# A change to a kernel

A Trainium2 kernel in raw Bass. Each change is traced through the code before it is run; then its result is given, and at the end why.

## The inputs

From the reference program:

~~~python
D_MODEL = 1024
BATCH = 1
SEQ = 512
DEPTH = 1
D_MIX = D_MODEL
D_LRU = D_MIX // 2
D_CONV = D_MIX - D_LRU
LRU_HEADS = 8
LRU_HEAD_DIM = D_LRU // LRU_HEADS
LRU_CONV_WIDTH = 4
LRU_C = 8.0
LRU_A_MIN = 0.9
LRU_A_MAX = 0.999
CONV_GROUPS = 8
CONV_GROUP_DIM = D_CONV // CONV_GROUPS
CONF_KERNEL = 31
PEER_HEADS = 8
PEER_N_KEYS = 128
PEER_N_EXPERTS = PEER_N_KEYS ** 2
PEER_D_QUERY = 256
PEER_HALF = PEER_D_QUERY // 2
PEER_TOPK = 16
PEER_BLOCK = 128
EPS = 1e-6
DEPTH_2 = 2
N_A_LAYERS = (DEPTH_2 + 1) // 2
N_B_LAYERS = DEPTH_2 - N_A_LAYERS
HEAD_DIM = 64
N_HEADS = D_MODEL // HEAD_DIM
N_KV = 4
GQA_R = N_HEADS // N_KV
KV_DIM = N_KV * HEAD_DIM
NUM_BUCKETS = 32
MAX_DISTANCE = 2048
CMP_BLOCK = 32
CMP_STRIDE = 16
CMP_HIDDEN = 256
SEL_BLOCK = 64
SEL_TOPN = 8
SEL_Q_CHUNK = 16
FORCE_BONUS = 100.0
WIN = 256
BAND_BLOCK = 128
DILATIONS = ((128, 1), (512, 4), (2048, 16))
N_DIL = len(DILATIONS)
FFN_HIDDEN = -(-8 * D_MODEL // (3 * 256)) * 256
RMS_EPS = 1e-6
def setup_inputs(seed=0):
    out = dict(first_inputs(seed))
    for name, value in second_inputs(seed + 1).items():
        if name != "x":
            out[name + "_2"] = value
    return out
def setup_inputs(seed=0):
    import zlib
    import numpy as np
    out = dict(_drawn_inputs(seed))
    spreads = {}
    factors = {'lru_b_rg': 6.112,
     'lru_b_ig': 5.395,
     'beta_lru': 2.999,
     'beta_conv': 2.772,
     'a_b_gate_2': 3.275,
     'a_pe_k_2': 8.0,
     'kv_norm_2': 4.103}
    for name, (base, spread) in spreads.items():
        noise = np.random.default_rng([zlib.crc32(name.encode()), seed]).standard_normal(out[name].shape)
        drawn = base * np.exp(spread * noise) if base else spread * noise
        out[name] = __import__('jax').numpy.asarray(drawn.astype(out[name].dtype))
    for name, factor in factors.items():
        out[name] = (out[name] * factor).astype(out[name].dtype)
    return out
~~~

## The kernel

This version passes the check below. Parts that the changes do not touch are left out, as marked.

~~~python
from contextlib import ExitStack
import numpy as np
import concourse.bass as bass
from concourse import mybir
P = 128
ALU = mybir.AluOpType
ACT = mybir.ActivationFunctionType
F32 = mybir.dt.float32
F32R = mybir.dt.float32r
I32 = mybir.dt.int32
U32 = mybir.dt.uint32
AX_X = mybir.AxisListType.X
T = 512
TT = T // P
D = 1024
# ... lines 16 to 20 left out
PH, NKEY, TOPK = 8, 128, 16
SLOTS = PH * TOPK
HP = 2 * PH
NH, DH, NKV = 16, 64, 4
GR = NH // NKV
FK = 2816 // P
NBUCKET = 32
NCMP = (T - 32) // 16 + 1
CMP_POS = 32
# ... lines 30 to 59 left out
FIRST_UNIT, FIRST_TILE = {}, {}
# ... lines 61 to 65 left out
ARENA = 32000
# ... lines 67 to 70 left out
IN_ORDER = (8, 9, 10, 11, 14, 15, 18, 19, 12, 13, 16, 17) + tuple(range(8))
IN_UNITS = len(IN_ORDER)
DIAGS = 4
POOL_TAPS = (15, 15, 12, 4)
PRODS = 4
HALF_ROWS = 2048
# ... lines 77 to 82 left out
class Steps:
    def __init__(self, eng, sem):
        self.eng, self.sem, self.base, self.k = eng, sem, 0, 0
    def do(self, ins):
        ins.then_inc(self.sem, 1)
# ... lines 88 to 98 left out
        self.before = self.s.base, self.s.k
# ... lines 100 to 107 left out
def program(nc, t):
    with ExitStack() as ctx:
        def sb(name, shape, dtype=F32):
            return ctx.enter_context(nc.sbuf_tensor(name, shape, dtype))
        def sem(name):
            return ctx.enter_context(nc.semaphore(name))
        ps = ctx.enter_context(nc.psum_tensor("ps", [P, 8, 512], F32))
# ... lines 115 to 141 left out
        class Region:
            def __init__(self, at=0):
                self.at = at
            def take(self, *shape):
                size = int(np.prod(shape))
                ap = arena[:, self.at:self.at + size]
                self.at += size
                assert self.at <= ARENA, self.at
                names = "abcd"[:len(shape)]
                if len(shape) > 1:
                    ap = ap.rearrange(f"p ({' '.join(names)}) -> p {' '.join(names)}",
                                      **dict(zip(names[:-1], shape[:-1])))
                return ap
# ... lines 155 to 181 left out
        low = e.take(4, 2 * D)
        qT = low[:, 3, :].rearrange("p (a b) -> p a b", b=T)
        q_first = low[:, 3, :].rearrange("p (a b) -> p a b", b=P)
        skT = e.take(HP, NKEY)
        s_all = e.take(TT, HP * NKEY)
# ... lines 187 to 189 left out
        uvrow = [(low[:, 0, :], low[:, 1, :]), (low[:, 2, :], mid[:, 0, :]), (mid[:, 1, :], mid[:, 2, :]),
                 (mid[:, 3, :], mid[:, 4, :]), (skT.rearrange("p a b -> p (a b)"), low[:, 3, :]),
# ... lines 192 to 197 left out
        hot = arena[:, e.at - 2 * TOPK * TOPK:e.at].rearrange("p (a b c) -> p a b c", a=2, b=TOPK)
# ... lines 199 to 206 left out
        proj = a.take(20, T)
        vtok = a.take(2, TT, 256)
        hg = a.take(2, 2, 2, 2 * NCMP)
        kcmp = a.take(2, NCMP)
        vcmp = a.take(256)
        gateA = a.take(TT, 3 * NH)
# ... lines 213 to 219 stand in the diff
        in_early = [early.take(T - P) for _ in range(15)]
        in_early += [Region(ARENA - (T - P)).take(T - P)] + [ring[:, j, D:D + T - P] for j in range(RING)]
# ... lines 222 to 232 stand in the diff
        attn = sq
        f = Region()
        scaled, silu, gated = f.take(2, T), f.take(2, T), f.take(2, T)
        sums_f = arena[:, 0:3 * T].rearrange("p (a b) -> p a b", a=3)
        sums_a = sq[:, 2:6, :]
        def rounded(name, at, *shape):
            assert at % 32 == 0
            return nc.alloc_sbuf_tensor_at(name, [P, *shape], F32R, offset=at)
        n_hi, n_lo = rounded("n_hi", n_at, DK, T), rounded("n_lo", sq_at, DK, T)
        at = [arena_at + 4 * f.at + 4 * x for x in (0, FK * T)] + [arena_at + 4 * (ARENA - 11 * P * x) for x in (4, 2)]
        assert f.at + 2 * FK * T <= ARENA - 4 * 11 * P and a.at <= ARENA - 4 * 11 * P
        hid_hi, hid_lo = rounded("hid_hi", at[0], FK, T), rounded("hid_lo", at[1], FK, T)
        w_hi, w_lo = rounded("w_hi", at[2], 2, 11 * P), rounded("w_lo", at[3], 2, 11 * P)
        b = Region()
        qB, kvB, vtokB = b.take(24, T), b.take(12, T), b.take(3, TT, 256)
        ptB = b.take(2, 20 * P)
        pB = Pieces([b.take(2 * 1280), b.take(2 * 1280), kvB.rearrange("p a b -> p (a b)")[:, 6 * T:6 * T + 2 * 1280]])
        mxB, denB, invB = b.take(3, 2, 4), b.take(3, 2), b.take(3, 2)
# ... lines 251 to 258 stand in the diff
        y_squared, conv_added, yb_ready, lru_added, yl_ready = (sem(x) for x in (
            "y_squared", "conv_added", "yb_ready", "lru_added", "yl_ready"))
        out_added, ffn_ready, tok_scaled = sem("out_added"), sem("ffn_ready"), sem("tok_scaled")
        half_done = sem("half_done")
        w_landed = [sem(f"w_landed{j}") for j in range(RING)]
        unit_done = sem("unit_done")
        tile_drained = sem("tile_drained")
# ... lines 266 to 274 left out
        rel_neg, row_ready, row_copied, rows_stored = sem("rel_neg"), sem("row_ready"), sem("row_copied"), sem("rows_stored")
# ... lines 276 to 318 left out
        def act_stage(act, name, feed=(), first=None, drain=None, unroll=False):
            _, units, kt = next(s for s in STREAM if s[0] == name)
            u0, rounds = FIRST_UNIT[name], units // RING
            def hi(i, no):
# ... lines 323 to 325 left out
                act.copy(w_hi[:, j % 2, 0:kt * P], ring[:, j, 0:kt * P]).then_inc(split_hi, 1)
# ... lines 327 to 360 left out
        def add_square(dve, name, k):
# ... lines 362 to 364 left out
            dve.tensor_tensor(sums_f[:, 0, :], sums_f[:, 0, :], sums_f[:, 1 + k % 2, :], ALU.add).then_inc(square_added, 1)
# ... lines 366 to 368 left out
        def take_root(act, name):
            act.wait_ge(mean_done, MEANS[name])
            act.activation(std[:, :], bank(4), ACT.Sqrt, bias=eps).then_inc(root_done, 1)
# ... lines 372 to 411 left out
        def add_residual(dve, name, ks=range(DK)):
            kt = next(s for s in STREAM if s[0] == name)[2]
            per, tiles = (2, 2) if kt == 11 else (1, RING)
            for k in ks:
                unit_full(dve, name, k // tiles, per * (k % tiles) + per - 1)
                dve.tensor_tensor(hs[k], bank(k % tiles), hs[k], ALU.add).then_inc(tile_drained, 1)
# ... lines 418 to 449 left out
        AU, AO = FIRST_UNIT["a_in"], FIRST_TILE["a_in"]
# ... lines 451 to 488 left out
        def peer_pe(pe):
# ... lines 490 to 518 left out
            def rest_scores(hd):
                pe.wait_ge(tile_drained, REST_O + 2 * hd + 2)
                pe.wait_ge(scores_drained, PH + 2 * hd)
                for tiles in ((1, 2), (3,)):
                    for tt in tiles:
                        for x in range(2):
                            at = 256 * (tt - tiles[0]) + P * x
# ... lines 526 to 566 left out
            def turn_sum(tt):
                for q in range(2):
# ... lines 569 to 571 left out
                    for j in range(4):
                        tr = pe.transpose(ps[:, 5 + q, P * j:P * j + P], acc[q][:, P * j:P * j + P], ident)
                    tr.then_inc(acc_turned, 1)
            def bias_row(c):
# ... lines 576 to 587 stand in the diff
                    pe.wait_ge(w_landed[p % RING], 16 * ((AU + p) // RING + 1))
                if p == 0:
                    pe.wait_ge(in_ready, k + 1)
                mm = pe.matmul(ps[:, p % 2, 0:EARLY], ring[:, p % RING, k * P:(k + 1) * P], n[:, k, 0:EARLY],
# ... lines 592 to 630 left out
        def early_add(dve, x):
# ... lines 632 to 638 left out
            dve.tensor_tensor(total, total, sums_a[:, 2 + which, 0:EARLY], ALU.add).then_inc(square_added, 1)
        def peer_act(act):
# ... lines 641 to 650 left out
            def token_root():
                act.wait_ge(mean_done, MEANS["tok"])
                act.activation(tok_std[:, :], ps[:, 1, 0:TT], ACT.Sqrt, bias=eps).then_inc(root_done, 1)
            def keep_first_query(hd):
                act.wait_ge(unit_done, QU + 2 * hd + 2)
                act.copy(q_first[:, 2 * hd:2 * hd + 2, :].rearrange("p a b -> p (a b)"),
                         ps[:, 2 + hd % 2, 0:2 * P]).then_inc(tile_drained, 2)
            def keep_first_scores(hd):
                act.wait_ge(scores_full, hd + 1)
                act.copy(s_all[:, 0, 256 * hd:256 * hd + 256], ps[:, 4 + hd % 2, 0:256]).then_inc(scores_drained, 1)
            def keep_rest_query(u):
                act.wait_ge(unit_done, REST_U + u + 1)
                act.wait_ge(scores_full, PH + 2 * max(0, u // 2 - 1))
                act.copy(qT[:, u % 4, 0:T - P], ps[:, 2 + u % 2, 0:T - P]).then_inc(tile_drained, 1)
            def keep_rest_scores(hd):
                act.wait_ge(scores_full, PH + 2 * hd + 1)
                act.copy(s_all[:, 1:3, 256 * hd:256 * hd + 256],
                         bank(4).rearrange("p (a b) -> p a b", a=2)).then_inc(scores_drained, 1)
                act.wait_ge(scores_full, PH + 2 * hd + 2)
                act.copy(s_all[:, 3, 256 * hd:256 * hd + 256], ps[:, 5, 0:256]).then_inc(scores_drained, 1)
            def keep_tokens():
                for q in range(2 * TT):
                    act.wait_ge(tok_turned, q + 1)
                    act.copy(ntok[:, q // 2, 512 * (q % 2):512 * (q % 2) + 512], bank(6 + q % 2)).then_inc(tok_copied, 1)
# ... lines 675 to 687 left out
            def gelu(no):
                p = pair_of(no)
                act.wait_ge(dots_ready, no + 1)
                tt = no // TILE_GROUPS
                act.activation(gel[:, p, :], dots[:, p, :], ACT.Gelu_apprx_tanh,
# ... lines 693 to 708 stand in the diff
                    if tt:
                        act.wait_ge(acc_turned, 2 * tt)
                    act.copy(acc[q], bank(2 * (tt % 2) + q)).then_inc(acc_ready, 1)
            def early_rhs(k):
                act.wait_ge(peer_added, 2 * (TT - 1))
                act.wait_ge(uv_used, last_use[5] + 1)
                act.activation(n[:, k, 0:EARLY], h[:, k, 0:EARLY], ACT.Copy,
# ... lines 716 to 721 stand in the diff
                hd, g = divmod(no, GROUPS)
                if no in (4, 6):
                    keep_first_scores(HEADS_FIRST + no // 2 - 2)
# ... lines 725 to 744 left out
        def retrieve(dve, step, tt, i):
            dve.wait_ge(scores_drained, i + 1 if tt == 0 else PH + 2 * (i + 1))
            step.do(dve.tensor_copy(scur.rearrange("p a b -> p (a b)"),
                                    s_all[:, tt, 2 * NKEY * i:2 * NKEY * i + 2 * NKEY]))
# ... lines 749 to 796 left out
            dve.scalar_tensor_tensor(out=expert_id[:, tt, TOPK * i:TOPK * i + TOPK],
                                     in0=pick[:, 0, :], scalar=float(NKEY), in1=pick[:, 1, :],
                                     op0=ALU.mult, op1=ALU.add).then_inc(ids_ready, 1)
# ... lines 800 to 810 left out
        def dot_products(dve, no):
            (tt, _), p = place_of(no), pair_of(no)
            dve.wait_ge(uv_landed[p], 16 * PAIR * landings[no][1])
            for r in range(PAIR):
                u = uvrow[p][r][:, 0:D]
                ins = dve.tensor_tensor_reduce(out=u, in0=u, in1=ntok[:, tt, :], scale=1.0, scalar=0.0, op0=ALU.mult,
                                               op1=ALU.add, accum_out=dots[:, p, r:r + 1])
            ins.then_inc(dots_ready, 1)
        def weights(dve, no):
# ... lines 820 to 823 left out
            for r in range(PAIR):
                ins = dve.tensor_scalar(diag[:, no % DIAGS, r, :], ident, gel[:, p, r:r + 1], gate[:, tt, slot + r:slot + r + 1],
                                        ALU.mult, ALU.mult)
            ins.then_inc(diag_ready, 1)
        def peer_dve(dve, step):
# ... lines 829 to 834 left out
            def add_sum(tt):
                for q in range(2):
                    dve.wait_ge(acc_turned, 2 * tt + q + 1)
                    part = h[:, 4 * q:4 * q + 4, P * tt:P * tt + P]
                    dve.tensor_tensor(part, ps[:, 5 + q, :].rearrange("p (a b) -> p a b", a=4), part,
                                      ALU.add).then_inc(peer_added, 1)
            for no in range(ALL_GROUPS):
# ... lines 842 to 850 left out
                if no == LATE_GROUPS:
                    dve.memset(relb[NBUCKET:NBUCKET + 1, :], NEG).then_inc(rel_neg, 1)
# ... lines 853 to 856 left out
        def peer_pool(pool):
            pool.wait_ge(ylru_ready, LK)
            pool.dma_start(skT, t["sub_keys"]).then_inc(sk_in, 16)
# ... lines 860 to 872 left out
            for no in range(ALL_GROUPS):
                gather(no)
                if no == WG_AT:
                    pool.dma_start(wg, t["a_gate"]).then_inc(wg_in, 16)
                    pool.dma_start(pe2, t["pe"]).then_inc(pe_in, 16)
                    pool.dma_start(w2, t["w2"]).then_inc(w2_in, 16)
                if no == WG_AT + GROUPS:
                    pool.wait_ge(wg_in, 16)
                    pool.wait_ge(in_gain_ready, 1)
                    pool.tensor_tensor(wg, wg, spread(in_gain[:, :], 3 * NH), ALU.mult).then_inc(wg_scaled, 1)
        silu_ready = {x: sem(f"silu_ready_{x}") for x in "ab"}
# ... lines 884 to 964 left out
        def branches(L, s, half):
# ... lines 966 to 968 left out
            rows, keys, cols = slice(lo, lo + 64), P * (qt + 1), slice(P * qt, P * qt + P)
            kv = slice(64 * g, 64 * g + 64)
            if L is LA:
                k0 = max(0, qt - 2)
                wide = keys - P * k0
# ... lines 974 to 982 left out
            wide = keys - P * k0
# ... lines 984 to 1068 left out
        def copy_chunk(copy, L, s, c, done):
# ... lines 1070 to 1072 left out
            if full:
                ins = copy(dst[:, 0:P * full], src[:, 0:P * full])
            if full < len(chunk):
                w = chunk[-1][1][1]
                ins = copy(dst[0:w, P * full:P * len(chunk)], src[0:w, P * full:P * len(chunk)])
            ins.then_inc(done, 1)
        def attn_dve(dve, step, L):
# ... lines 1080 to 1120 left out
            def scale(s):
                sides = [branches(L, s, half) for half in range(2)]
                dve.wait_ge(L.inv_ready, s + 1)
                if A:
                    for b in sides[0].values():
                        pr = L.p[:, s % 3, b.at:b.at + b.width]
                        ins = dve.tensor_scalar(pr, pr, L.inv[:, s % 3, 0, b.slot:b.slot + 1], None, ALU.mult)
                    b, by = sides[1]["sel"], L.inv[:, s % 3, 1, 1:2]
                else:
                    pr = L.p[:, s % 3, 0:sum(b.width for b in sides[0].values())]
                    ins = dve.tensor_scalar(pr, pr, L.inv[:, s % 3, 0:1], None, ALU.mult)
                    b, by = sides[1][2], L.inv[:, s % 3, 1:2]
                ins.then_inc(L.scaled, 1)
# ... lines 1134 to 1143 left out
        def attn_act(act, L):
            A = L is LA
            def exponentials(s):
# ... lines 1147 to 1151 left out
                for half in range(2):
                    if not A:
                        n_all = sum(b.width for b in sides[half].values())
                        pr = L.p[:, s % 3, 1280 * half:1280 * half + n_all]
                        ins = act.activation(pr, pr, ACT.Exp, bias=L.mx[:, s % 3, half, 3:4], scale=-1.0,
# ... lines 1157 to 1159 left out
                    for b in sides[half].values():
                        pr = L.p[:, s % 3, b.at:b.at + b.width]
                        ins = act.activation(pr, pr, ACT.Exp, bias=L.mx[:, s % 3, half, b.slot:b.slot + 1], scale=-1.0,
                                             accum_out=L.den[:, s % 3, half, b.slot:b.slot + 1])
                ins.then_inc(L.exp_done, 1)
# ... lines 1165 to 1181 left out
        def attn_pool(pool, L):
            for s in range(STEPS):
                pool.wait_ge(L.inv_ready, s + 1)
                side = branches(L, s, 1)
                if L is LA:
                    for b in (side["win"], side["cmp"]):
                        pr = L.p[:, s % 3, b.at:b.at + b.width]
                        ins = pool.tensor_scalar(pr, pr, L.inv[:, s % 3, 1, b.slot:b.slot + 1], None, ALU.mult)
                else:
                    pr = L.p[:, s % 3, 1280:1280 + side[0].width + side[1].width]
                    ins = pool.tensor_scalar(pr, pr, L.inv[:, s % 3, 1:2], None, ALU.mult)
                ins.then_inc(L.scaled_rest, 1)
        def attn_tables(sp, L):
# ... lines 1195 to 1197 left out
            for it in range(8):
                head, x = heads(it)[0], it % 2
                if it >= 2:
                    sp.wait_ge(L.bank_read, PER * TT * (it - 1))
                if L is LA:
                    sp.dma_start(tabA[:, x, :, 0:512], toeplitz(head, "sel", 512)).then_inc(L.tab_in[x], 16)
                    sp.dma_start(tabA[:, x, :, 512:896], toeplitz(head, "win", 384)).then_inc(L.tab_in[x], 16)
                else:
                    sp.dma_start(tabB0[x], toeplitz(head, "dil0", 256)).then_inc(L.tab_in[x], 16)
                    sp.dma_start(tabB[:, x, :, 0:512], toeplitz(head, "dil1", 512)).then_inc(L.tab_in[x], 16)
                    sp.dma_start(tabB[:, x, :, 512:1024], toeplitz(head, "dil2", 512)).then_inc(L.tab_in[x], 16)
        wg_in, w1_in, w2_in, pe_in, tcmp_in = (sem(x) for x in ("wg_in", "w1_in", "w2_in", "pe_in", "tcmp_in"))
        gl_ready, gl_biased, gate_ready, vt_turned, vt_copied, cin_ready, hc_ready, hg_ready, cmp_ready, cmp_copied = (
# ... lines 1211 to 1216 stand in the diff
                if q >= 2:
                    pe.wait_ge(copied, q - 1)
                for j in range(4):
                    tt, gp = 2 * tp + j // 2, j % 2
                    tr = pe.transpose(ps[:, banks[q % 2], P * j:P * j + P], src[:, first[x] + gp, P * tt:P * tt + P], ident)
# ... lines 1222 to 1238 left out
                for j in range(RING):
                    drain_unit(dve, name, dst, i, j, scale)
        IN_BANKS = (0, 1, 2, 3, 6)
# ... lines 1242 to 1249 stand in the diff
            pe.wait_ge(in_ready, DK + 1)
            pe.wait_ge(tile_drained, AO + IN_UNITS)
            for p in range(IN_UNITS):
                pe.wait_ge(w_landed[p % RING], 16 * ((AU + IN_UNITS + p) // RING + 1))
                for k in range(DK):
# ... lines 1255 to 1261 stand in the diff
            pe.wait_ge(tile_drained, AO + IN_UNITS + 1)
            for tt in range(TT):
                tr = pe.transpose(ps[:, 5, P * tt:P * tt + P], rstd[:, P * tt:P * tt + P], ident)
# ... lines 1265 to 1271 stand in the diff
                                       cin[:, kv, p, :], start=p == 0,
                                       stop=p == CMP_POS // 2 - 1)
                    mm.then_inc(hc_ready, 1)
            pe.wait_ge(tile_drained, AO + IN_UNITS + 12)
            turn_values(pe, proj, (14, 18), 2, vt_turned, vt_copied, (1, 2))
            pe.wait_ge(gl_biased, 1)
            pe.wait_ge(w2_in, 16)
            pe.wait_ge(hg_ready, 4)
            for half in range(2):
                for tile in range(2):
                    pe.matmul(ps[64 * half:64 * half + 64, 4, 0:62], w2[:, 0, tile, :], hg[:, 0, tile, half, :],
                              start=tile == 0, stop=tile == 1)
            for g in range(NKV):
                u, half = divmod(g, 2)
                for tile in range(2):
                    mm = pe.matmul(ps[0:NCMP, 5, 64 * g:64 * g + 64], hg[:, 1, tile, half, NCMP * u:NCMP * u + NCMP],
# ... lines 1288 to 1291 left out
            pe.matmul(ps[:, 7, 0:TT * 48], flip, gateA.rearrange("p a b -> p (a b)"), start=True,
                      stop=True).then_inc(gate_flipped, 1)
            pe.wait_ge(cmp_copied, 2)
            pe.wait_ge(tile_drained, AO + 2 * IN_UNITS)
# ... lines 1296 to 1298 left out
        def layer_a_act(act):
            act.wait_ge(square_added, 2 * DK - 2)
            act.wait_ge(peer_added, 2 * TT)
            act.activation(sums_a[:, 2:4, :].rearrange("p a b -> p (a b)").rearrange("p (k t) -> p k t", k=DK),
                           h[:, :, EARLY:T], ACT.Square).then_inc(square_ready, 1)
            act.wait_ge(mean_done, MEANS["a_mix"])
# ... lines 1305 to 1318 stand in the diff
            attn_act(act, LA)
        def layer_a_dve(dve, step):
            dve.wait_ge(peer_added, 2 * TT)
# ... lines 1322 to 1324 left out
            step.do(dve.tensor_reduce(sums_a[:, 0, EARLY:T], last.rearrange("p k t -> p t k"), AX_X, ALU.add))
# ... lines 1326 to 1328 left out
            dve.tensor_reduce(sums_a[:, 1, EARLY:T], last.rearrange("p k t -> p t k"), AX_X, ALU.add).then_inc(square_added, 1)
# ... lines 1330 to 1342 left out
            dve.wait_ge(rows_stored, 32)
            dve.wait_ge(tile_drained, AO + IN_UNITS)
            def drain_in(p):
                u = IN_ORDER[p]
                for cols, src in ((slice(0, EARLY), in_early[p]), (slice(EARLY, T), last_columns(p))):
                    to, by = proj[:, u, cols], rstd[:, cols]
                    if src is not in_early[p]:
                        dve.wait_ge(unit_done, AU + IN_UNITS + 4 * (p // 4) + 4)
                    if u < 8:
                        to = to.rearrange("p (a t) -> p a t", t=P)
                        src, by = (x.rearrange("p (a t) -> p a t", t=P)[:, :, ::-1] for x in (src, by))
                        ins = dve.scalar_tensor_tensor(out=to, in0=src, scalar=-DH ** -0.5, in1=by, op0=ALU.mult, op1=ALU.mult)
# ... lines 1355 to 1374 stand in the diff
                step.do(dve.scalar_tensor_tensor(out=hs[k], in0=hs[k], scalar=col("fin1_g", k), in1=first_rstd,
                                                 op0=ALU.mult, op1=ALU.mult))
            step.settle()
            dve.wait_ge(turned_rstd, 1)
            step.do(dve.tensor_copy(rstd_tok[:, :], ps[:, 5, 0:T:P]))
            step.settle()
            dve.wait_ge(gb_in, 16)
            for tt in range(TT):
                ins = dve.scalar_tensor_tensor(out=gateA[:, tt, :], in0=ps[:, 7, 48 * tt:48 * tt + 48],
                                               scalar=rstd_tok[:, tt:tt + 1], in1=gate_bias[:, :], op0=ALU.mult, op1=ALU.add)
            ins.then_inc(gl_biased, 1)
            copy_values(dve, vtok, 2, vt_turned, vt_copied, (1, 2))
            dve.wait_ge(gate_flipped, 1)
            step.do(dve.tensor_copy(gateA.rearrange("p a b -> p (a b)"), ps[:, 7, 0:TT * 48]))
# ... lines 1389 to 1395 left out
        def layer_a_sp(sp):
            sp.wait_ge(rows_stored, 32)
            for x in range(8):
                src = bass.AP(tensor=rows_dram.tensor, offset=ROW_AT["cmp"] + x,
                              ap=[[CMP_LEN, 16], [ROWLEN, NH], [1, CMP_COLS]])
                sp.dma_start(tcmp[16 * x:16 * x + 16, :, :], src).then_inc(tcmp_in, 16)
            sp.wait_ge(tile_drained, AO + 2 * IN_UNITS)
            attn_tables(sp, LA)
# ... lines 1404 to 1413 left out
            pe.wait_ge(tile_drained, FIRST_TILE["kv"] + 12)
# ... lines 1415 to 1432 left out
        def layer_b_dve(dve, step):
# ... lines 1434 to 1448 left out
            for j in range(RING):
                drain_unit(dve, "b_q", qB, 0, j, -DH ** -0.5)
            copy_values(dve, vtokB, 3, vt_turned_b, vt_copied_b)
            drain_units(dve, "b_q", qB, 1, 6, -DH ** -0.5)
# ... lines 1453 to 1458 left out
        def layer_b_sp(sp):
            sp.wait_ge(tile_drained, FIRST_TILE["b_down"] - 2 * FK - DK)
            attn_tables(sp, LB)
        @block.sync
        def _(sp):
            def load_x(k):
                sp.dma_start(h[:, 2 * k:2 * k + 2, :], t["x"][:, 2 * k:2 * k + 2, :]).then_inc(x_in[k], 16)
            for name, units, kt in STREAM:
                u0 = FIRST_UNIT[name]
                if name == "a_out":
                    layer_a_sp(sp)
                if name == "b_out":
                    layer_b_sp(sp)
                if name == "a_in":
# ... lines 1473 to 1483 stand in the diff
                        sp.wait_ge(unit_done, u0 + past + RING * i + j - RING + 1)
                    sp.dma_start(ring[:, j, 0:kt * P],
                                 t[name][bass.ds(RING * i + j, 1)].rearrange("u p c -> p (u c)")).then_inc(w_landed[j], 16)
                if u0 == 0:
# ... lines 1488 to 1491 left out
                    sp.dma_start(consts[:, :], t["consts"]).then_inc(const_in, 16)
                    load(0, 2, True)
                    load(0, 3, True)
                if name == "w_out":
                    for j in range(RING):
                        load(0, j, False)
                    for j in range(RING):
                        sp.wait_ge(half_done, j + 1)
                        load(1, j, True)
                    continue
                if name in ("w_q", "a_in"):
                    for part in range(2):
                        with sp.Fori(0, units // 2 // RING) as i:
# ... lines 1505 to 1507 left out
                with sp.Fori(1 if u0 == 0 else 0, units // RING) as i:
                    for j in range(RING):
                        load(i, j, False)
            for k in range(0, DK, 2):
                sp.wait_ge(n_ready, k + 1)
                sp.dma_start(t["out"][:, k:k + 1, :], n[:, k:k + 1, :]).then_inc(out_done, 16)
            sp.wait_ge(out_done, 16 * DK)
        @block.tensor
        def _(pe):
# ... lines 1517 to 1535 left out
            def lru_gates():
                pe.wait_ge(gw_in, 32)
# ... lines 1538 to 1546 left out
            pe.wait_ge(const_in, 16)
# ... lines 1548 to 1570 left out
            def out_half(u, x):
# ... lines 1572 to 1574 left out
                for k in range(LK):
                    if u == 0:
                        pe.wait_ge((yb_ready, yl_ready)[x], k + 1)
                    at = (LK * (u % 2) + k) * P
# ... lines 1579 to 1606 left out
        def _(act):
            act.dma_start(vec[:, :], t["vec"]).then_inc(vec_in, 16)
# ... lines 1609 to 1615 left out
            act.wait_ge(const_in, 16)
            act.wait_ge(mean_done, MEANS["mix"])
            act.activation(std[:, :], bank(4), ACT.Sqrt, bias=eps).then_inc(root_done, 1)
# ... lines 1619 to 1635 left out
            def group_root(c):
                act.wait_ge(var_ready, c + 1)
                act.activation(group_std(c), group_var(c), ACT.Sqrt, bias=eps).then_inc(cstd_ready, 1)
            def conv_out(c):
                act.wait_ge(cn_ready, c + 1)
                act.activation(cacc[:, c, :], cacc[:, c, :], ACT.Silu, scale=col("conf_g", c),
                               bias=col("conf_nb", c)).then_inc(yconv_ready, 1)
# ... lines 1643 to 1646 left out
            def keep_gates(c):
                for g in range(4):
                    act.wait_ge(gates_ready, 4 * c + g + 1)
                    dst, bias = (igate, "b_ig") if g % 2 else (rgate, "b_rg")
                    act.activation(dst[:, g // 2, c, :], bank(4 + g % 2), ACT.Sigmoid,
                                   bias=col(bias, LK * (g // 2) + c)).then_inc(gates_read, 1)
            def gelu_gate(c):
                act.wait_ge(tile_drained, 12 + c + 1)
                act.activation(gelug[:, c, :], gelug[:, c, :], ACT.Gelu_apprx_tanh).then_inc(gelu_ready, 1)
            act.wait_ge(vec_in, 16)
# ... lines 1657 to 1707 left out
            act.activation(std[:, :], bank(5), ACT.Sqrt, bias=eps).then_inc(root_done, 1)
# ... lines 1709 to 1712 left out
            act.activation(lru_std, bank(7), ACT.Sqrt, bias=eps).then_inc(root_done, 1)
# ... lines 1714 to 1722 left out
        def _(dve):
# ... lines 1724 to 1731 left out
            dve.wait_ge(vec_in, 16)
# ... lines 1733 to 1737 left out
            for k in range(DK):
# ... lines 1739 to 1741 left out
                if k % 2:
                    for x in (k - 1, k):
                        if x:
# ... lines 1745 to 1747 left out
                            dve.tensor_tensor(sq[:, 0, :], sq[:, 0, :], sq[:, x, :], ALU.add).then_inc(row_added, 1)
            dve.wait_ge(lam_act, 1)
            dve.tensor_scalar(lamw[:, 2, :], lamw[:, 1, :], 1.0, None, ALU.add).then_inc(lam_dve, 1)
# ... lines 1751 to 1780 left out
            def conv_merge(c):
                dve.wait_ge(pool_added, pool_ops[c + 1])
                step.settle()
                dve.tensor_tensor(cacc[:, c, :], cacc[:, c, :], conv_part(c), ALU.add).then_inc(conv_ready, 1)
            def lru_conv(c):
                dve.wait_ge(tile_drained, 4 + c + 1)
                step.do(dve.tensor_scalar(xc[:, c, :], xpad[:, c, 0:T], col("lru_w", c), col("lru_b", c), ALU.mult, ALU.add))
                for tap in range(1, LRU_TAPS):
                    step.settle()
                    ins = dve.scalar_tensor_tensor(out=xc[:, c, :], in0=xpad[:, c, tap:tap + T], scalar=col("lru_w", LK * tap + c),
# ... lines 1791 to 1793 left out
                    else:
                        ins.then_inc(xc_ready, 1)
# ... lines 1796 to 1800 left out
            def lru_weight(d):
                dve.wait_ge(asq_ready, d + 1)
                dve.scalar_tensor_tensor(out=wrk[:, d], in0=wrk[:, d], scalar=1.0, in1=tanh_la[:, d],
                                         op0=ALU.add, op1=ALU.mult).then_inc(w_ready, 1)
# ... lines 1805 to 1833 left out
            dve.scalar_tensor_tensor(out=lamw[:, 5, :], in0=lamw[:, 3, :], scalar=-8.0, in1=lamw[:, 0, :],
                                     op0=ALU.mult, op1=ALU.add).then_inc(lam_dve, 1)
# ... lines 1836 to 1872 left out
            for c in range(1, LK):
# ... lines 1874 to 1876 left out
                dve.tensor_tensor(sq[:, LK, :], sq[:, LK, :], sq[:, LK + c, :], ALU.add).then_inc(lru_added, 1)
# ... lines 1878 to 1888 left out
            def add_ffn_square(k):
# ... lines 1890 to 1892 left out
                dve.tensor_tensor(sq[:, 0, :], sq[:, 0, :], sq[:, k, :], ALU.add).then_inc(row_added, 1)
            for k in range(DK):
# ... lines 1895 to 1897 left out
                dve.tensor_tensor(hs[k], hs[k], out_scaled[:, k % 2, :], ALU.add).then_inc(out_added, 1)
# ... lines 1899 to 1916 left out
        def _(pool):
            pool.wait_ge(gw_zero, 2)
            for half in range(2):
                pool.dma_start(gw[64 * half:64 * half + 64, :, 64 * half:64 * half + 64],
                               t["gw"][half]).then_inc(gw_in, 16)
            pool.dma_start(gate_bias[:, :], t["gate_bias"].partition_broadcast(P)).then_inc(gb_in, 16)
            def conv_adds(c):
# ... lines 1924 to 1927 left out
                for x in range(0, 4, 2):
                    first, second = prod(x), prod(x + 1)
                    pool.tensor_tensor((a, b)[x // 2], first, second, ALU.add).then_inc(pool_added, 1)
                for x in range(4, POOL_TAPS[c]):
                    y = (a, b)[x % 2]
                    pool.wait_ge(pool_added, op + x - 3)
                    pool.tensor_tensor(y, y, prod(x), ALU.add).then_inc(pool_added, 1)
                pool.wait_ge(pool_added, op + POOL_TAPS[c] - 2)
                pool.tensor_tensor(a, a, b, ALU.add).then_inc(pool_added, 1)
# ... lines 1937 to 1941 left out
            for c in range(1, LK):
# ... lines 1943 to 1945 left out
                pool.tensor_tensor(sq[:, 0, :], sq[:, 0, :], sq[:, c, :], ALU.add).then_inc(conv_added, 1)
# ... lines 1947 to 1974 left out
    for name, (top, size, allowed) in ROWS.items():
# ... lines 1976 to 1981 left out
def constants():
# ... lines 1983 to 1990 left out
    c[:, 4 * P + TOPK + 1:5 * P + TOPK + 1] = np.eye(P)[::-1]
    c[:, 5 * P + TOPK + 1:] = np.eye(P) - c[:, 3 * P:4 * P]
    return c
def layout(i):
    g = {k: np.asarray(v) for k, v in i.items()}
# ... lines 1996 to 1999 left out
    gw = np.stack([g["lru_w_rg"][0], g["lru_w_ig"][0]], 1).reshape(2, 2, LK, 2, 64, 64)
    gw = gw.transpose(3, 4, 0, 1, 2, 5).reshape(2, 64, 4 * LK, 64)
# ... lines 2002 to 2004 left out
    def down(w):
        return np.ascontiguousarray(np.asarray(w).reshape(2, 11, P, DK, P).transpose(3, 0, 2, 1, 4)
                                    .reshape(2 * DK, P, 11 * P))
    def out_halves(u):
        u = u.reshape(LK, 2, P, 2, LK * P)
        return np.ascontiguousarray(u.transpose(3, 0, 2, 1, 4)[::-1].reshape(DK, P, DK * P))
    qw = g["b_w_q_2"][0]
    bq = np.concatenate([paired(qw[:, d * D:(d + 1) * D], 1) for d in range(3)], 1)
    kvw = g["kv_w_2"].reshape(D, 3, 2, 256).transpose(0, 2, 1, 3).reshape(D, 1536)
    return {
        "x": np.ascontiguousarray(g["x"][0].reshape(T, DK, P).transpose(2, 1, 0)),
        "consts": constants(), "onehot": bias_onehot(), "rel_bias_2": g["rel_bias_2"],
        "vec": np.ascontiguousarray(np.concatenate([columns(v) for v in vec], 1)),
        "gw": np.ascontiguousarray(gw), "gate_bias": np.ascontiguousarray(g["a_b_gate_2"][0]),
        "w_in": units(g["w_in"][0], in_order),
        "w_out": out_halves(units(g["w_out"][0])),
        "w_q": units(g["peer_w_q"][0]),
        "sub_keys": np.ascontiguousarray(g["peer_sub_keys"][0].transpose(3, 0, 1, 2).reshape(P, HP, NKEY)),
# ... lines 2023 to 2029 stand in the diff
                                   .transpose(2, 0, 1, 3)),
        "a_out": units(paired(g["a_w_out_2"][0], 0)),
# ... lines 2032 to 2035 left out
def kernel(**inputs):
# ... lines 2037 to 2047 left out
    return np.ascontiguousarray(out.transpose(2, 1, 0)).reshape(1, T, D)
~~~

## The check

Each version is built for the chip and then run in the instruction-level simulator with its race detector on. The run must end, and the outputs must be finite and agree with the reference within bounds. A version can fail by a data race, a semaphore race, a deadlock, NaN or inf, wrong values, a read of memory that it has not written, or a refusal by the build. The simulator fills memory that was never written with NaN and refuses most reads of bytes that still belong to an earlier tile.

## Change 1, to the kernel above

~~~diff
--- before.py
+++ after.py
@@ -213,7 +213,7 @@
         after = a.at
         small = sq[:, 0:2, :].rearrange("p a b -> p (a b)")
         wg = small[:, 0:3 * NH * DK].rearrange("p (a b) -> p a b", a=DK)
-        pe2 = small[:, 384:448].rearrange("p (a b) -> p a b", a=2)
+        pe2 = small[:, 384:416].rearrange("p (a b) -> p a b", a=2)
         w2 = small[:, 448:704].rearrange("p (a b c) -> p a b c", a=2, b=2)
         relb = small[:, 704:704 + NH]
         early = Region(20 * T)
@@ -222,11 +222,13 @@
         assert e.at <= ARENA - (T - P)
         wide = Region(early.at)
         w1 = wide.take(2, CMP_POS // 2, 256)
-        cin = wide.take(2, CMP_POS // 2, NKV * NCMP)
+        cin = wide.take(2, CMP_POS // 2, NKV * NCMP + 1)
+        hid_bias = wide.take(2, 2, 1)
         a2 = Region(after)
         pA, ptA = a2.take(3, 2 * 928), a2.take(2, 16 * P)
         mxA, denA, invA = a2.take(3, 2, 3), a2.take(3, 2, 3), a2.take(3, 2, 3)
-        onehot, rowbuf = low[:, 3, :], skT.rearrange("p a b -> p (a b)")
+        onehot = [low[:, 3, :], s_all[:, 0, :]]
+        rowbuf = [skT.rearrange("p a b -> p (a b)"), s_all[:, 1, :]]
         tables = Region(ARENA - 4 * 896)
         assert max(a2.at, wide.at) <= tables.at
         tabA = tables.take(2, 2, 896)
@@ -251,8 +253,8 @@
         tabB = n[:, :, :].rearrange("p a b -> p (a b)").rearrange("p (x y d) -> p x y d", x=2, y=2)
         tabB0 = [x[:, :].rearrange("p (y d) -> p y d", y=2) for x in (std, rstd)]
         x_in = [sem(f"x_in{j}") for j in range(TT)]
-        vec_in, const_in, gw_in, onehot_in, rel_in = (sem(x) for x in (
-            "vec_in", "const_in", "gw_in", "onehot_in", "rel_in"))
+        vec_in, const_in, gw_in, onehot_in, onehot_in_b, rel_in = (sem(x) for x in (
+            "vec_in", "const_in", "gw_in", "onehot_in", "onehot_in_b", "rel_in"))
         mix_ready, row_squared, row_added = sem("mix_ready"), sem("row_squared"), sem("row_added")
         prod_ready, pool_added, asq_ready, ix_ready, gelu_ready = (sem(x) for x in (
             "prod_ready", "pool_added", "asq_ready", "ix_ready", "gelu_ready"))
@@ -576,12 +578,12 @@
                 if c == 0:
                     pe.wait_ge(rel_in, 16)
                     pe.wait_ge(rel_neg, 1)
-                pe.wait_ge(onehot_in, 16 * (c // 4 + 1))
+                pe.wait_ge((onehot_in, onehot_in_b)[c // 4], 16)
                 if c >= 2:
                     pe.wait_ge(row_copied, c - 1)
                 w = min(512, ROWLEN - 512 * c)
                 pe.matmul(ps[0:NH, 4 + c % 2, 0:w], relb[0:NBUCKET + 1, :],
-                          onehot[0:NBUCKET + 1, 512 * (c % 4):512 * (c % 4) + w], start=True, stop=True).then_inc(row_ready, 1)
+                          onehot[c // 4][0:NBUCKET + 1, 512 * (c % 4):512 * (c % 4) + w], start=True, stop=True).then_inc(row_ready, 1)
             def early_in(p, k):
                 if k == 0:
                     pe.wait_ge(tile_drained, AO + p - 1)
@@ -693,16 +695,14 @@
                                scale=tok_scale[:, tt:tt + 1]).then_inc(gel_ready, 1)
             def keep_row(c):
                 act.wait_ge(row_ready, c + 1)
-                if c == 4:
-                    act.wait_ge(rows_stored, 16)
                 w, x = min(512, ROWLEN - 512 * c), c // 4
-                act.mul(rowbuf[0:NH, 512 * (c % 4):512 * (c % 4) + w], ps[0:NH, 4 + c % 2, 0:w],
+                act.mul(rowbuf[x][0:NH, 512 * (c % 4):512 * (c % 4) + w], ps[0:NH, 4 + c % 2, 0:w],
                         -1.0).then_inc(row_copied, 1)
                 if c in (3, NROWCHUNK - 1):
                     act.wait_ge(row_copied, c + 1)
                     size = min(HALF_ROWS, ROWLEN - HALF_ROWS * x)
                     act.dma_start(rows_dram[:, HALF_ROWS * x:HALF_ROWS * x + size],
-                                  rowbuf[0:NH, 0:size]).then_inc(rows_stored, 16)
+                                  rowbuf[x][0:NH, 0:size]).then_inc(rows_stored, 16)
             def keep_sum(tt):
                 for q in range(2):
                     act.wait_ge(uv_used, TILE_GROUPS * (tt + 1))
@@ -716,6 +716,8 @@
                                scale=in_gain[:, k:k + 1]).then_inc(in_ready, 1)
             def keep_early_in(p):
                 act.wait_ge(unit_done, AU + p + 1)
+                if p == 0:
+                    act.wait_ge(rows_stored, 32)
                 act.copy(in_early[p], ps[:, p % 2, 0:EARLY]).then_inc(tile_drained, 1)
             for no in range(ALL_GROUPS):
                 gelu(no)
@@ -1211,6 +1213,7 @@
             sem(x) for x in ("gl_ready", "gl_biased", "gate_ready", "vt_turned", "vt_copied", "cin_ready", "hc_ready",
                              "hg_ready", "cmp_ready", "cmp_copied"))
         vt_turned_b, vt_copied_b, gate_flipped = sem("vt_turned_b"), sem("vt_copied_b"), sem("gate_flipped")
+        bias_kept = sem("bias_kept")
         def turn_values(pe, src, first, groups, turned, copied, banks=(6, 7)):
             for q in range(2 * groups):
                 x, tp = divmod(q, 2)
@@ -1242,8 +1245,8 @@
         def last_columns(p):
             return ps[:, IN_BANKS[p // 4], P * (p % 4):P * (p % 4) + P]
         def hidden(kv, tile):
-            at = NKV * NCMP * tile
-            return ps[:, 4 * kv, at:at + NKV * NCMP]
+            at = (NKV * NCMP + 1) * tile
+            return ps[:, 4 * kv, at:at + NKV * NCMP + 1]
         def layer_a_pe(pe):
             pe.wait_ge(peer_added, 2 * TT)
             gate_logits(pe, TT - 1, range(DK)).then_inc(gl_ready, 1)
@@ -1255,7 +1258,7 @@
                     mm = pe.matmul(last_columns(p), ring[:, p % RING, k * P:(k + 1) * P], n[:, k, EARLY:T],
                                    start=k == 0, stop=k == DK - 1)
                 mm.then_inc(unit_done, 1)
-                if p == 5:
+                if p == 2:
                     pe.wait_ge(square_added, ADDS["a_ffn"])
                     for x in range(2):
                         pe.matmul(bank(4 + x), ones_d, sums_a[:, x, :], start=True, stop=True).then_inc(mean_done, 1)
@@ -1265,7 +1268,7 @@
             tr.then_inc(turned_rstd, 1)
             pe.wait_ge(w1_in, 16)
             for kv in range(2):
-                pe.wait_ge(cin_ready, kv + 1)
+                pe.wait_ge(cin_ready, kv + 2)
                 for tile in range(2):
                     for p in range(CMP_POS // 2):
                         mm = pe.matmul(hidden(kv, tile), w1[:, kv, p, P * tile:P * tile + P],
@@ -1305,14 +1308,24 @@
             act.activation(std[:, :], bank(4), ACT.Sqrt, bias=eps).then_inc(root_done, 1)
             act.wait_ge(ratio_ready, 1)
             act.activation(std[:, :], sums_a[:, 3, :], ACT.Sqrt, bias=eps).then_inc(root_done, 1)
+            for kv in range(2):
+                act.wait_ge(tile_drained, AO + IN_UNITS + 2 * kv + 2)
+                for g in range(NKV):
+                    rows, at = slice(64 * (g % 2), 64 * (g % 2) + 64), NCMP * (2 * (g % 2) + g // 2)
+                    for ab in range(2):
+                        ins = act.copy(cin[64 * ab:64 * ab + 64, kv, :, at:at + NCMP].rearrange("p c b -> p b c"),
+                                       proj[rows, 8 + 2 * kv + g // 2, 16 * ab:16 * ab + 16 * NCMP].rearrange("p (b c) -> p b c", c=16))
+                ins.then_inc(cin_ready, 1)
             act.wait_ge(gl_biased, 1)
             act.activation(gateA, gateA, ACT.Sigmoid).then_inc(gate_ready, 1)
-            act.wait_ge(tile_drained, AO + IN_UNITS + 10)
             for kv in range(2):
+                act.wait_ge(hc_ready, 2 * kv + 2)
                 for tile in range(2):
-                    act.wait_ge(hc_ready, 2 * kv + 2)
-                    act.activation(hg[:, kv, tile].rearrange("p a b -> p (a b)"), hidden(kv, tile),
-                                   ACT.Gelu_apprx_tanh).then_inc(hg_ready, 1)
+                    act.copy(hid_bias[:, kv, tile, :], hidden(kv, tile)[:, NKV * NCMP:]).then_inc(bias_kept, 1)
+                for tile in range(2):
+                    act.wait_ge(bias_kept, 2 * kv + tile + 1)
+                    act.activation(hg[:, kv, tile].rearrange("p a b -> p (a b)"), hidden(kv, tile)[:, 0:NKV * NCMP],
+                                   ACT.Gelu_apprx_tanh, bias=hid_bias[:, kv, tile, :]).then_inc(hg_ready, 1)
             act.wait_ge(cmp_ready, 1)
             act.copy(kcmp, ps[:, 4, 0:62]).then_inc(cmp_copied, 1)
             act.copy(vcmp[0:NCMP, :], ps[0:NCMP, 5, 0:256]).then_inc(cmp_copied, 1)
@@ -1355,20 +1368,9 @@
                     else:
                         ins = dve.tensor_tensor(to, src, by, ALU.mult)
                 ins.then_inc(tile_drained, 1)
-            for p in range(4):
-                drain_in(p)
             dve.wait_ge(pe_in, 16)
-            dve.wait_ge(tile_drained, AO + IN_UNITS + 4)
-            for kv in range(2):
-                for g in range(NKV):
-                    rows, at = slice(64 * (g % 2), 64 * (g % 2) + 64), NCMP * (2 * (g % 2) + g // 2)
-                    for ab in range(2):
-                        ins = dve.tensor_tensor(
-                            cin[64 * ab:64 * ab + 64, kv, :, at:at + NCMP].rearrange("p c b -> p b c"),
-                            proj[rows, 8 + 2 * kv + g // 2, 16 * ab:16 * ab + 16 * NCMP].rearrange("p (b c) -> p b c", c=16),
-                            pe2[rows, kv, 16 * ab:16 * ab + 16].unsqueeze(1).broadcast_to([64, NCMP, 16]), ALU.add)
-                ins.then_inc(cin_ready, 1)
-            for p in range(4, IN_UNITS):
+            dve.tensor_copy(cin[:, :, :, NKV * NCMP:], pe2.unsqueeze(3)).then_inc(cin_ready, 1)
+            for p in range(IN_UNITS):
                 drain_in(p)
             dve.wait_ge(gl_ready, 1)
             for k in range(DK):
@@ -1473,11 +1475,9 @@
                     sp.wait_ge(uv_used, last_use[4] + 1)
                     sp.dma_start(relb[0:NBUCKET, :], t["rel_bias_2"]).then_inc(rel_in, 16)
                     for x in range(2):
-                        if x:
-                            sp.wait_ge(row_ready, 4)
                         size = min(HALF_ROWS, ROWLEN - HALF_ROWS * x)
-                        sp.dma_start(onehot[0:NBUCKET + 1, 0:size],
-                                     t["onehot"][:, HALF_ROWS * x:HALF_ROWS * x + size]).then_inc(onehot_in, 16)
+                        sp.dma_start(onehot[x][0:NBUCKET + 1, 0:size],
+                                     t["onehot"][:, HALF_ROWS * x:HALF_ROWS * x + size]).then_inc((onehot_in, onehot_in_b)[x], 16)
                     sp.wait_ge(uv_used, last_use[6] + 1)
                 def load(i, j, first, past=0):
                     if not first:
@@ -2023,7 +2023,8 @@
         "peer_uv": np.ascontiguousarray(np.concatenate([g["peer_u"][0], g["peer_v"][0]], 1)),
         "a_in": units(np.concatenate([paired(a_in[:, :D], 1), a_in[:, D:D + 1536]], 1), IN_ORDER),
         "a_gate": np.ascontiguousarray(a_in[:, D + 1536:].reshape(DK, P, 3 * NH).transpose(1, 0, 2)),
-        "pe": np.ascontiguousarray(np.stack([np.tile(g["a_pe_k_2"][0].T, (2, 1)), np.tile(g["a_pe_v_2"][0].T, (2, 1))], 1)),
+        "pe": np.ascontiguousarray(np.stack([g["a_pe_k_2"][0], g["a_pe_v_2"][0]]).reshape(2, 2, CMP_POS // 2, DH)
+                                   .transpose(1, 3, 0, 2).reshape(P, 2, CMP_POS // 2)),
         "w1": np.ascontiguousarray(np.stack([g["a_w1_k_2"][0], g["a_w1_v_2"][0]]).reshape(2, 2, CMP_POS // 2, DH, 256)
                                    .transpose(1, 3, 0, 2, 4).reshape(P, 2, CMP_POS // 2, 256)),
         "w2": np.ascontiguousarray(np.stack([g["a_w2_k_2"][0], g["a_w2_v_2"][0]]).reshape(2, 2, P, DH)
~~~

### Trace

1. The hunks, in order.
   - `pe2` shrinks to `small[:, 384:416]`.
   - `cin` gains one column per tap and `hid_bias` is new. `onehot` and `rowbuf` become two-entry lists, the second entries being `s_all[:, 0, :]` and `s_all[:, 1, :]`.
   - `onehot_in_b` is a new semaphore.
   - `bias_row` waits and reads by `c // 4`.
   - `keep_row` drops its `rows_stored` wait and uses `rowbuf[x]`.
   - `keep_early_in` gains a `rows_stored` wait at `p == 0`.
   - `bias_kept` is a new semaphore.
   - `hidden` becomes 125 columns wide, in banks 0 and 4.
   - The mean matmuls move from `p == 5` to `p == 2` (banks 4 and 5).
   - The PE wait becomes `cin_ready, kv + 2`.
   - ACT takes over the `cin` fills, and the Gelu takes a bias.
   - DVE loses its `cin` adds, copies `pe2` into column 124 and then drains all units.
   - SP loads both one-hot halves without a wait between them.
   - `layout` gives `pe` the shape [P, 2, 16].

2. Space. NCMP = 480 // 16 + 1 = 31, so NKV * NCMP = 124. `in_early` has 15 tiles of 384 from 10240, so `early.at` is 16000 by the printed takes. `w1` takes 8192, to 24192; `cin` takes 2 * 16 * 125 = 4000, to 28192; `hid_bias` takes 4, to 28196. `tables.at` is 32000 - 3584 = 28416. The assertion holds with 220 floats (880 bytes) to spare.

3. The position bias in arithmetic. `pe` becomes (ab, d) by (kv, tap), the same order as `w1`'s `.transpose(1, 3, 0, 2, 4)`. Column 124 of `cin` therefore yields w1 times pe, the term formerly added to the input. `pe2.unsqueeze(3)` is [P, 2, 16, 1], as is `cin[:, :, :, 124:]`, and the DMA into `pe2` is [P, 2, 16]. ACT computes func(scale * in + bias), as the Trainium skill's ScalarE page states, so Gelu with `hid_bias[:, kv, tile, :]`, a [P, 1] operand, is the same function. Values agree.

4. ACT's fills. For g = 0, `at` = 0; for g = 3, `at` = 31 * 3 = 93, ending at 124. For ab = 1 the source is columns 16 to 512 of `proj`, inside T. The columns written by ACT and DVE are disjoint and cover 0 to 125. For kv = 0 the sources are units 8 and 9, which `IN_ORDER` puts at p = 0 and 1; the wait `AO + IN_UNITS + 2` covers both. For kv = 1, units 10 and 11 are p = 2 and 3, covered by + 4. Source and destination halves differ in start partition, in multiples of 64; the Trainium skill gives no rule against that for ScalarE.

5. Can `cin_ready >= 2` be met by two ACT increments without DVE's? ACT's first fill waits for p = 1, drained by DVE after its `tensor_copy` to `cin`. DVE is a strict FIFO, and its `tensor_copy` precedes those drains. The sequence is DVE 1, ACT 2, ACT 3. The wait for 2 means kv = 0 and the wait for 3 means kv = 1. The count is right.

6. One-hot and row buffers. SP issues both loads after `uv_used, last_use[4] + 1`, each with its own semaphore, and PE waits for 16 on the one for its half. Chunks 0 to 3 use index 0 and later chunks index 1. ACT writes `rowbuf[1]` in `s_all[:, 1, :]`, a separate row from the one-hot in `s_all[:, 0, :]`, so the dropped wait guarded only the old shared buffer. The retrievals of token tiles 0 and 1 read those rows before the expert ids, gathers and dots that lead to late `uv_used` counts. Whether another `uvrow` pair lies in `s_all` is in left-out lines 192 to 197; no fault is claimed.

7. Does `in_early` overwrite a row still being stored? `keep_early_in(0)` waits for `rows_stored, 32` on the ACT queue before the first such write, and DVE waits for 32 before `cin`. That closes for those two. The `w1` load is in left-out lines.

8. Was the removed ACT wait `AO + IN_UNITS + 10` needed? `hg` spans 12288 to 12784, over `in_early[5]` and `in_early[6]`. ACT still waits for `gl_biased`, which DVE signals after all 20 drains. It closes.

9. The mean matmuls at p = 2. They wait for `square_added`, raised by DVE before its drains, from sums that need no unit beyond the early ones. Banks 4 and 5 are not in `IN_BANKS` (0, 1, 2, 3, 6). DVE's drains need `unit_done` only afterwards. No cycle appears: PE's `cin_ready` wait leads to ACT, then to DVE drains of p up to 3, then to `unit_done` 4, all earlier on PE.

10. Bias copy. ACT waits for `hc_ready, 2 * kv + 2`, copies column 124 of both tiles, then waits for `bias_kept` at 1 and 2, later 3 and 4, before each Gelu. The read after write on ACT is guarded. The two accumulation groups in one bank run one after the other, so the second group's first matmul harms nothing.

11. Bank 0 on entry to `hidden`. `last_columns(p)` for p = 0 to 3 is bank 0, columns 0, 128, 256 and 384 onward. `hidden(0, tile)` writes bank 0, columns 0 to 125 and 125 to 250. The old DVE block waited for `tile_drained, AO + IN_UNITS + 4` before any `cin_ready`, so all four reads of bank 0 had finished before PE wrote there. What does PE wait for now? `tile_drained, AO + IN_UNITS + 1`, then `w1_in`, then `cin_ready, 2`. The second `cin_ready` comes from ACT's kv = 0 fill, which waited for + 2 only. Thus p = 0 and 1 are ordered before the matmul.

12. Are p = 2 and 3 ordered some other way? DVE's `drain_in(2)` reads `ps[:, 0, 256:384]` and `drain_in(3)` reads `ps[:, 0, 384:512]`, with only `unit_done` before them. ACT reaches + 4 only in its kv = 1 round, and PE asks for that as `cin_ready, 3`, after all of kv = 0's matmuls. No printed wait puts these two reads before the writes of `hidden(0, ...)`. The bytes differ, but bank and partitions are the same. The Trainium skill's PSUM page says a TensorE write and a VectorE read in the same bank and quadrant collide even at disjoint columns, and asks for semaphores by bank.

13. How likely is an overlap in time? ACT makes eight copies of 496 elements before its increment, by the ScalarE figures about 0.6 µs each, near 5 µs in all. DVE needs four operations for p = 2 and 3, about 2 µs. On the usual schedule the reads finish first, so a detector that looks only at simultaneous access may see nothing; one that asks for an ordering edge sees the hazard. The drains themselves wait for a whole bank, `AU + IN_UNITS + 4 * (p // 4) + 4`, although unit p's own columns need less.

14. Other banks. `turn_values` in banks 1 and 2 waits for + 12, which covers p = 4 to 11. `hidden(1)` in bank 4 follows the root reads through the drains. `ps[..., 4, ...]` and `ps[..., 5, ...]` later follow `hg_ready, 4` and `gl_biased`. These close.

15. Weighing. Values, space, counts and progress hold on the printed lines. The one open fault is the missing order between PE's kv = 0 hidden matmuls and DVE's reads of bank 0 for p = 2 and 3, left when the + 4 wait went. The forecast is a PSUM bank conflict, with a real chance of passing because the timing gap is wide.

Verdict before the run: it fails with a data race (chance of passing: 42 in 100).

### Result

The version failed with a data race.

~~~text
PsumBankConflict: PSUM bank conflict (core 0): PE WRITE(ps) and the earlier DVE READ(ps) both use PSUM bank 0, partitions 0-31, and nothing orders them: the earlier instruction is DVE instruction #3076 and engine PE is only synchronized with DVE instructions through #3072.
Prior Instruction I-15048 : DVE TensorTensor wait:S[unit_done]>=80 out=[dt.float32@arena_set+6016:[[32000, 128], [1, 128]]] in=[dt.float32@ps_set+384:[[4096, 128], [1, 128]], dt.float32@rstd_set+384:[[512, 128], [1, 128]]] op=AluOpType.mult  update:S[tile_drained]++1
Current Instruction I-3348 :  PE Matmult wait:S[cin_ready]>=2 out=[dt.float32@ps_set:[[4096, 128], [1, 125]]] in=[dt.float32@arena_set+24192:[[32000, 128], [1, 125]], dt.float32@arena_set+16000:[[32000, 128], [1, 128]]] start_tensor_calc=True stop_tensor_calc=False tile_size=(128, 128) tile_position=(0, 0) 
~~~

## Trying a fix

Step 12 found this fault. PE's Matmult on `cin_ready` >= 2 writes `ps` bank 0; DVE #3076 reads column 384, p = 3, and PE is synchronized only through #3072. Before `hidden(0, ...)`, PE needs `AO + IN_UNITS + 4`, which covers p = 2 and 3.

~~~diff
--- before.py
+++ after.py
@@ -1268,4 +1268,5 @@
             tr.then_inc(turned_rstd, 1)
             pe.wait_ge(w1_in, 16)
+            pe.wait_ge(tile_drained, AO + IN_UNITS + 4)
             for kv in range(2):
                 pe.wait_ge(cin_ready, kv + 2)
~~~

The new wait puts all four bank 0 drains before the first hidden matmul. It closes no cycle: those drains need `unit_done` for four units, which PE has issued long before, and rows already stored. No space or increment changes. The remaining risk is a second fault behind the first, likely around `hid_bias`, the two-writer `cin_ready` or buffers in left-out lines; the printed waits cover these, so passing is likely. Chance of passing: 86 in 100.

The patched version passed the check.

The run confirms that the added wait removes the conflict in the simulator; the patched version was not run on a chip. It cures the fault: both remaining bank 0 reads now precede the first hidden matmul. Given up is any overlap of the kv = 0 matmuls with the drains of p = 2 and 3. "the printed waits cover these" claims too much for "buffers in left-out lines", where it is a guess.

## Why change 1 failed

What decides is order by PSUM bank and quadrant. By the rule of step 12, a TensorE write and a VectorE read that overlap in time there collide even at disjoint columns, and the read mostly returns wrong data. Before the change, DVE's own wait for its four drains stood in front of every `cin_ready` increment and so protected the bank. Whether the two would overlap on a chip depends on timing and is not run.

The trace in hindsight. The forecast before the run was right, and steps 11 and 12 decided it; both hold. The message's addresses for `cin` and `w1` also confirm those two offsets in step 2. Step 13's doubt is settled: the checker asks for an ordering edge, whatever the time gap; the step's durations are estimates, not run. Steps 6 and 7 rested partly on left-out lines. The patched version passes with those parts unchanged, which clears them for the simulator only. The trace named no second fault, and the passing run showed none.

To carry over. When a producer moves to another engine with a weaker wait, list every access that the old, stronger wait also ordered, in PSUM by bank and quadrant and not only by the bytes that the new producer needs.
